# A change to a kernel

A Trainium2 kernel in raw Bass for eight cores. Each change is traced through the code before it is run; then its result is given, and at the end why.

## The inputs

From the reference program:

~~~python
D_MODEL = 2048
BATCH = 8
SEQ = 2048
DEPTH = 1
D_MIX = D_MODEL
HEAD_DIM = 64
D_ATTN = D_MIX // 2
N_Q_HEADS = D_ATTN // HEAD_DIM
N_KV_HEADS = 4
Q_PER_KV = N_Q_HEADS // N_KV_HEADS
D_KV = N_KV_HEADS * HEAD_DIM
WINDOW = 128
BLOCK = 128
ROPE_THETA = 10000.0
D_SSM = D_MIX - D_ATTN
SSM_GROUP = 16
N_SSM_GROUPS = D_SSM // SSM_GROUP
SSM_STATE = 64
D_IN = D_ATTN + 2 * D_KV + D_SSM
D_FF = ((8 * D_MODEL // 3 + 255) // 256) * 256
RMS_EPS = 1e-6
kernel_name = 'hymba_swa_sink_s5_sandwich_block'
def setup_inputs(seed: int = 0) -> dict:
    key = jax.random.key(seed)
    ks = jax.random.split(key, 24)
    f32 = jnp.float32
    def nrm(k, shape, scale):
        return jax.random.normal(k, shape, f32) * scale
    def gain(k, width):
        return 1.0 + nrm(k, (DEPTH, width), 0.05)
    G, N, P = N_SSM_GROUPS, SSM_STATE, SSM_GROUP
    x = nrm(ks[0], (BATCH, SEQ, D_MODEL), 1.0)
    positions = jnp.tile(jnp.arange(SEQ, dtype=jnp.int32)[None, :], (BATCH, 1))
    return {
        'x': x,
        'positions': positions,
        'g_pre_mix': gain(ks[1], D_MODEL),
        'w_in': nrm(ks[2], (DEPTH, D_MODEL, D_IN), D_MODEL ** -0.5),
        'sinks': nrm(ks[3], (DEPTH, N_Q_HEADS), 1.0),
        'a_re': -0.5 + nrm(ks[4], (DEPTH, G, N), 0.01),
        'a_im': math.pi * jnp.arange(N, dtype=f32)[None, None, :] + nrm(ks[5], (DEPTH, G, N), 0.01),
        'log_dt': jax.random.uniform(ks[6], (DEPTH, G), f32, math.log(1e-3), math.log(1e-1)),
        'b_re': nrm(ks[7], (DEPTH, G, N, P), (2 * P) ** -0.5),
        'b_im': nrm(ks[8], (DEPTH, G, N, P), (2 * P) ** -0.5),
        'c_re': nrm(ks[9], (DEPTH, G, P, N), (2 * N) ** -0.5),
        'c_im': nrm(ks[10], (DEPTH, G, P, N), (2 * N) ** -0.5),
        'd_skip': nrm(ks[11], (DEPTH, G, P), 1.0),
        'w_glu': nrm(ks[12], (DEPTH, D_SSM, D_SSM), D_SSM ** -0.5),
        'b_glu': nrm(ks[13], (DEPTH, D_SSM), 0.01),
        'g_attn_out': gain(ks[14], D_ATTN),
        'g_ssm_out': gain(ks[15], D_SSM),
        'w_o': nrm(ks[16], (DEPTH, D_MIX, D_MODEL), D_MIX ** -0.5),
        'g_post_mix': gain(ks[17], D_MODEL),
        'g_pre_ffn': gain(ks[18], D_MODEL),
        'w_gate': nrm(ks[19], (DEPTH, D_MODEL, D_FF), D_MODEL ** -0.5),
        'w_up': nrm(ks[20], (DEPTH, D_MODEL, D_FF), D_MODEL ** -0.5),
        'w_down': nrm(ks[21], (DEPTH, D_FF, D_MODEL), D_FF ** -0.5),
        'g_post_ffn': gain(ks[22], D_MODEL),
    }
~~~

## The kernel

This version passes the check below. Parts that the changes do not touch are left out, as marked.

~~~python
import sys
import math
import heapq
import numpy as np
from contextlib import ExitStack
import concourse.bass as bass
import concourse.mybir as mybir
from concourse.bass_utils import run_bass_kernel_spmd
F32 = mybir.dt.float32
BF16 = mybir.dt.bfloat16
I32 = mybir.dt.int32
AF = mybir.ActivationFunctionType
ALU = mybir.AluOpType
AX = mybir.AxisListType
BASE = 17408
GRAN = 32
ESZ = {F32: 4, BF16: 2, I32: 4}
N_SP_SEMS = 44
N_SW_SEMS = 24
TABLE_US = 1.4
SET_OF = {AF.Exp: (6, 0), AF.Ln: (6,), AF.Sin: (18,), AF.Silu: (18,), AF.Gelu_apprx_tanh: (11,), AF.Tanh: (0, 11, 18)}
SET_NAME = {0: "exp_and_others", 6: "natural_log_exp_and_others", 18: "silu_and_others", 11: "gelu_apprx_tanh_and_others"}
# ... lines 23 to 25 left out
    def __init__(self):
        self.deps = {}
        self.rdeps = []
        self.dma = False
        self.sem = None
        self.val = 0
        self.prev = None
        self.signal = False
        self.aset = None
        self.nb = 0
        self.load = None
class Eng:
    def __init__(self, P, name):
        self.P = P
        self.name = name
    def __getattr__(self, method):
        P, name = self.P, self.name
        def call(*args, **kw):
            return P.record(name, method, args, kw)
        return call
def _free(ap):
    n = 1
    for s, c in ap.ap[1:]:
        n *= c
    return n
def ap_bytes(ap):
    n = 1
    for s, c in ap.ap:
        n *= c
    return n * ESZ[ap.dtype]
class Prog:
# ... lines 57 to 63 left out
        self.prio = 0.0
        self.exp0 = False
        self.tag = ""
        self.V = Eng(self, "vector")
        self.A = Eng(self, "scalar")
        self.G = Eng(self, "gpsimd")
        self.T = Eng(self, "tensor")
# ... lines 71 to 112 left out
        op.prio = self.prio
# ... lines 114 to 125 left out
    def group(self):
        P = self
        class G:
            def __enter__(s):
                P.cur = P.begin("tensor")
                return P.cur
            def __exit__(s, *a):
                P.cur = None
        return G()
    def _dep(self, op, d, raw):
        if d is op:
            return
        if d.eng == op.eng and not d.dma:
            if op.eng == "tensor" or (not raw and not op.dma and not STRICT):
                op.deps.setdefault(d.idx, 0)
                return
        op.deps[d.idx] = 1
# ... lines 143 to 211 left out
    def record(self, eng, method, args, kw):
# ... lines 213 to 224 left out
        return op
    def dma(self, out, in_, q="sync", rk=(), wk=(), cast=False, **kw):
        op = self.begin(q)
        op.dma = True
        kw = dict(kw, out=out, in_=in_)
        op.calls.append(("dma_start", (), kw))
        self.track(op, (), kw, "dma")
        self.touch(op, [("d", k) for k in rk], 0xFF, False)
        self.touch(op, [("d", k) for k in wk], 0xFF, True)
        nb = max(ap_bytes(out), ap_bytes(in_))
        tr = kw.get("transpose")
        op.dur = (1.5 if tr else 0.6) if q == "sync" else 1.0
        op.nb = nb / (200.0 if tr else 250.0) / 1000.0
        return op
    def pick(self, st):
        return st[0]
# ... lines 241 to 330 left out
    def emit(self):
# ... lines 332 to 380 left out
        with ExitStack() as st:
            sems = {e: st.enter_context(nc.semaphore("es_" + e)) for e in self.order}
            for pl in pools.values():
                for s in pl:
                    sems[s] = st.enter_context(nc.semaphore("d_%s%d" % s))
# ... lines 386 to 412 left out
PE_SLACK = 0.6
SLACK = 0.2
SWITCH_PRIO = 400.0
STRICT = True
D = 2048
L = 2048
NT = 16
DFF = 5632
NFC = 44
EPS = 1e-6
INV2PI = 1.0 / (2.0 * math.pi)
TWO_PI = 2.0 * math.pi * (1.0 - 2e-7)
MAGIC = 12582912.0
KB = 1024
C_INVF = 0
C_SINK = 32
C_GSSM = 48
C_BGLU = 56
C_ARA = 64
C_AIA = 96
C_LDA = 128
C_KT = 160
C_DSK = 177
NSM = 241
GPRIO = 405.0
APR = 10.0
ADV = 0.0
LOOK = 2
def build_nc():
    nc = bass.Bass("TRN2", target_bir_lowering=False)
    def din(name, shape, dt=F32):
        return nc.dram_tensor(name, list(shape), dt, kind="ExternalInput").ap()
    def dscr(name, shape, dt):
        return nc.dram_tensor(name, list(shape), dt, kind="Internal").ap()
# ... lines 447 to 451 left out
    gvecs = din("gvecs", [5, D])
# ... lines 453 to 460 left out
    out = nc.dram_tensor("out", [L, D], F32, kind="ExternalOutput").ap()
    hscr = dscr("hscr", [L, D], F32)
    ffscr = dscr("ffscr", [1024, D], F32)
# ... lines 464 to 466 left out
    def sb(nm, off, shape, dt):
        cnt[0] += 1
        return nc.alloc_sbuf_tensor_at("%s.%d" % (nm, cnt[0]), list(shape), dt, offset=BASE + off)
    def cap(t, off, dims):
        return bass.AP(tensor=t, offset=off, ap=[list(d) for d in dims])
    P = Prog(nc)
    V, A, G, T = P.V, P.A, P.G, P.T
    with ExitStack() as st:
        ps = st.enter_context(nc.psum_tensor("ps", [128, 8, 512], F32))
        psb = ps[:, :, :].bitcast(BF16)
        XN = 0
        QO = 64 * KB
        KVO = 96 * KB
        WSO = 114 * KB
        SO = 146 * KB
        CO = 198 * KB
# ... lines 483 to 507 left out
        def col(n=1):
            c = scol[0]
            scol[0] = (c + 8) % 64
            return stat[:, c:c + n, 0]
# ... lines 512 to 515 left out
        P.prio = -1000.0
# ... lines 517 to 519 left out
        xs = [sb("xs", SO + 24 * KB + 4 * KB * i, [128, 2048], BF16) for i in range(2)]
        w_in_v = w_in.rearrange("(c p) n -> p c n", p=128)
        def load_w(slot, c0, rk=(), wk=()):
            for i in range(2):
                P.dma(ws[slot][:, 8 * i:8 * i + 8, :], w_in_v[:, 8 * i:8 * i + 8, c0:c0 + 512], q="gpsimd", rk=rk,
                      wk=[(k, i) for k in wk])
# ... lines 526 to 530 left out
        load_w(0, 1536, wk=("wu",))
        V.tensor_copy(out=identb[:, :], in_=idf[:, :])
        V.tensor_scalar(out=negib[:, :], in0=idf[:, :], scalar1=-1.0, scalar2=None, op0=ALU.mult)
# ... lines 534 to 537 left out
        V.tensor_reduce(out=ngs[:, :], in_=sm[:, C_SINK:C_SINK + 16].rearrange("p (a b) -> p a b", a=4), axis=AX.X,
                        op=ALU.max, negate=True)
        V.tensor_scalar(out=hb[:, :], in0=sm[:, C_BGLU:C_BGLU + 8], scalar1=0.5, scalar2=None, op0=ALU.mult)
        def rstd(r, ms, k=0):
            A.activation(out=r, in_=ms, func=AF.Ln, bias=epsb[:, k:k + 1])
            A.activation(out=r, in_=r, func=AF.Exp, scale=-0.5)
        def frac(dst, src, tmp):
            V.tensor_scalar(out=tmp, in0=src, scalar1=MAGIC, scalar2=MAGIC, op0=ALU.add, op1=ALU.subtract)
            V.tensor_tensor(out=dst, in0=src, in1=tmp, op=ALU.subtract)
# ... lines 547 to 566 left out
        P.prio = -500.0
        for tt in range(NT):
            xnorm(tt)
        load_w(1, 2048)
        P.prio = 50.0
# ... lines 572 to 574 left out
        V.tensor_copy(out=posf[:, :], in_=posi[:, :])
        V.tensor_tensor(out=rt0[:, :, :], in0=cap(posf, 0, [[16, 128], [1, 16], [0, 32]]),
                        in1=cap(sm, C_INVF, [[NSM, 128], [0, 16], [1, 32]]), op=ALU.mult)
        V.tensor_scalar(out=rt0[:, :, :], in0=rt0[:, :, :], scalar1=INV2PI, scalar2=None, op0=ALU.mult)
        frac(rt2[:, :, :], rt0[:, :, :], rt1[:, :, :])
        A.activation(out=rt0[:, :, :], in_=rt2[:, :, :], func=AF.Abs)
        A.activation(out=snT[:, :, 1, :], in_=rt2[:, :, :], func=AF.Sin, scale=TWO_PI)
        A.activation(out=snT[:, :, 0, :], in_=rt2[:, :, :], func=AF.Sin, scale=-TWO_PI)
        A.activation(out=cosT[:, :, :], in_=rt0[:, :, :], func=AF.Sin, scale=-TWO_PI, bias=pih[:, :])
        P.prio = -100.0
        PR = QO
# ... lines 586 to 590 left out
        LP = sb("LP", PR + 14336, [128, 2, 544], F32)
        TT_ = [sb("TT", PR + 18688 + 2304 * i, [128, 576], F32) for i in range(4)]
        Kst = sb("Kst", PR + 27904, [128, 8, 128], BF16)
        sv = [sb("sv", PR + 29952 + 128 * i, [128, 32], F32) for i in range(12)]
        RO = SO + 32 * KB
# ... lines 596 to 602 left out
        ARA, AIA, LDA = (sm[:, c:c + 32] for c in (C_ARA, C_AIA, C_LDA))
        dtA, marg, thp, nr, den, f1, f2, fre, fim, den2, f3, f4 = [s[:, :] for s in sv[:12]]
        dt_t, marg_t, thp_t, fre_t, fim_t = sv[0], sv[1], sv[2], sv[7], sv[8]
        A.activation(out=dtA, in_=LDA, func=AF.Exp)
        V.tensor_tensor(out=marg, in0=ARA, in1=dtA, op=ALU.mult)
        V.scalar_tensor_tensor(out=thp, in0=AIA, scalar=INV2PI, in1=dtA, op0=ALU.mult, op1=ALU.mult)
        t0, t1, t2, t3 = [cap(t, 0, [[576, 128], [32, 17], [1, 32]]) for t in TT_]
        kbc = cap(sm, C_KT, [[NSM, 128], [1, 17], [0, 32]])
        V.tensor_tensor(out=t0, in0=cap(marg_t, 0, [[32, 128], [0, 17], [1, 32]]), in1=kbc, op=ALU.mult)
        A.activation(out=t0, in_=t0, func=AF.Exp)
        V.tensor_tensor(out=t1, in0=cap(thp_t, 0, [[32, 128], [0, 17], [1, 32]]), in1=kbc, op=ALU.mult)
        frac(t1, t1, t2)
        V.tensor_copy(out=f8[:, :], in_=TT_[1][:, 512:544])
        V.tensor_copy(out=rho8[:, :], in_=TT_[0][:, 512:544])
        A.activation(out=t2, in_=t1, func=AF.Abs)
        A.activation(out=t3, in_=t1, func=AF.Sin, scale=TWO_PI)
        A.activation(out=t2, in_=t2, func=AF.Sin, scale=-TWO_PI, bias=pih[:, :])
        LPr = LP[:, 0, :].rearrange("p (k q) -> p k q", q=32)
        LPi = LP[:, 1, :].rearrange("p (k q) -> p k q", q=32)
        V.tensor_tensor(out=LPr, in0=t0, in1=t2, op=ALU.mult)
        V.tensor_tensor(out=LPi, in0=t0, in1=t3, op=ALU.mult)
        lre, lim = LP[:, 0, 288:320], LP[:, 1, 288:320]
        V.tensor_scalar(out=nr, in0=lre, scalar1=-1.0, scalar2=None, op0=ALU.add)
        V.tensor_tensor(out=den, in0=ARA, in1=ARA, op=ALU.mult)
        V.tensor_tensor(out=den2, in0=AIA, in1=AIA, op=ALU.mult)
        V.tensor_tensor(out=den, in0=den, in1=den2, op=ALU.add)
        V.reciprocal(out=den, in_=den)
        V.tensor_tensor(out=f1, in0=nr, in1=ARA, op=ALU.mult)
        V.tensor_tensor(out=f2, in0=lim, in1=AIA, op=ALU.mult)
        V.tensor_tensor(out=f1, in0=f1, in1=f2, op=ALU.add)
        V.tensor_tensor(out=fre, in0=f1, in1=den, op=ALU.mult)
        V.tensor_tensor(out=f3, in0=lim, in1=ARA, op=ALU.mult)
        V.tensor_tensor(out=f4, in0=nr, in1=AIA, op=ALU.mult)
        V.tensor_tensor(out=f3, in0=f3, in1=f4, op=ALU.subtract)
        V.tensor_tensor(out=fim, in0=f3, in1=den, op=ALU.mult)
        def v16(ap_):
            return ap_.rearrange("p (q n) -> p q n", n=16)
# ... lines 640 to 643 left out
        V.tensor_tensor(out=u0, in0=Br, in1=frb, op=ALU.mult)
        V.tensor_tensor(out=u1, in0=Bi, in1=fib, op=ALU.mult)
        V.tensor_tensor(out=v16(Bb[:, 0, :]), in0=u0, in1=u1, op=ALU.subtract)
        V.tensor_tensor(out=u0, in0=Bi, in1=frb, op=ALU.mult)
        V.tensor_tensor(out=u1, in0=Br, in1=fib, op=ALU.mult)
        V.tensor_tensor(out=v16(Bb[:, 1, :]), in0=u0, in1=u1, op=ALU.add)
        A.activation(out=Bh[:, :, :], in_=Bb[:, :, :], func=AF.Copy)
        A.activation(out=Cf[:, 1, :], in_=Cf[:, 1, :], func=AF.Copy, scale=-1.0)
        def prep(b):
            q0 = 4 * b
            def lk(ri, k0, nk):
                return cap(LP, 544 * ri + 32 * k0 + q0, [[1088, 128], [1, 4], [32, nk], [0, 16]])
            def bc(t, ri, nk):
                return cap(t, 512 * ri + 16 * q0, [[1024, 128], [16, 4], [0, nk], [1, 16]])
            def o(t, nk):
                return cap(t, 0, [[576, 128], [16 * nk, 4], [16, nk], [1, 16]])
            def oA(ri):
                return cap(A1s[b % 2], 128 * ri, [[1024, 128], [256, 4], [16, 8], [1, 16]])
            def oC(ri):
                return cap(CLs[b % 3], 144 * ri, [[1152, 128], [288, 4], [16, 9], [1, 16]])
# ... lines 664 to 692 left out
        def bank3():
            bk = pj[0] % 3
            pj[0] += 1
            return bk
        def proj_u(h):
            sl = ws[h % 2]
            for tb in range(4):
                for blk in range(4):
                    bk = bank3()
                    with P.group():
                        for c in range(16):
                            T.matmul(ps[:, bk, :], lhsT=sl[:, c, blk * 128:(blk + 1) * 128],
                                     rhs=xnT[:, c, tb * 512:(tb + 1) * 512], start=(c == 0), stop=(c == 15))
                    A.activation(out=ust[:, blk, :, tb * 64:(tb + 1) * 64],
                                 in_=ps[:, bk, :].rearrange("p (c j) -> p j c", j=8), func=AF.Copy)
            for blk in range(4):
                c0 = (4 * h + blk) * 128
                P.dma(uscr[:, c0:c0 + 128, :].rearrange("j p c -> p j c"), ust[:, blk, :, :], wk=[("u", 4 * h + blk)])
        RK = WSO + 16 * KB
        rbuf = []
        for o_ in (RK, RK + 3072):
# ... lines 714 to 718 left out
        nh_ = [0]
        def load_h(segs, rk=()):
            w = wh[nh_[0] % 2]
            nh_[0] += 1
            o_ = 0
            for c0, n in segs:
                P.dma(w[:, :, o_:o_ + n], w_in_v[:, :, c0:c0 + n], q="gpsimd", rk=rk)
                o_ += n
            return w
        def rope(bk, tt):
            rr, rA, rB = rbuf[tt % 2]
            A.activation(out=rr[:, :], in_=ps[:, bk, 0:256], func=AF.Copy)
            V.tensor_tensor(out=rA[:, :], in0=rr[:, :], in1=cap(cosT, tt * 32, [[512, 128], [0, 8], [1, 32]]), op=ALU.mult)
            rv = rB[:, :].rearrange("p (h t d) -> p h t d", t=2, d=32)
            pv = rr[:, :].rearrange("p (h t d) -> p h t d", t=2, d=32)
            for t_ in range(2):
                G.tensor_tensor(out=rv[:, :, t_, :], in0=pv[:, :, 1 - t_, :],
                                in1=cap(snT, tt * 64 + 32 * t_, [[1024, 128], [0, 4], [1, 32]]), op=ALU.mult)
        def proj_h(kind, w, i0=0):
            for tt in range(NT):
# ... lines 739 to 753 left out
                else:
                    E_ = G if i0 < 4 else V
# ... lines 756 to 768 left out
        def ssm_tab(q):
            y, k = ytmp[q % 2], ktmp[q % 2]
            tf, tb_ = tabF[q % 2], tabB[q % 2]
            A.activation(out=y[:, :], in_=ctab[:, :], func=AF.Copy, scale=f8[:, q:q + 1])
            G.tensor_scalar(out=k[:, :], in0=y[:, :], scalar1=MAGIC, scalar2=MAGIC, op0=ALU.add, op1=ALU.subtract)
            G.tensor_tensor(out=y[:, :], in0=y[:, :], in1=k[:, :], op=ALU.subtract)
            A.activation(out=k[:, :], in_=y[:, :], func=AF.Abs)
            A.activation(out=tf[:, 1, :], in_=y[:, :], func=AF.Sin, scale=TWO_PI)
            A.activation(out=tf[:, 0, :], in_=k[:, :], func=AF.Sin, scale=-TWO_PI, bias=pih[:, :])
            A.activation(out=tb_[:, 1, :], in_=y[:, :], func=AF.Sin, scale=TWO_PI)
            A.activation(out=tb_[:, 2, :], in_=y[:, :], func=AF.Sin, scale=-TWO_PI)
            A.activation(out=tb_[:, 0, :], in_=k[:, :], func=AF.Sin, scale=-TWO_PI, bias=pih[:, :])
        def ssm_pair(q):
# ... lines 782 to 787 left out
            AT, CL, KT, U = A1Ts[b8 % 3], CLs[b8 % 3], KTs[b8 % 3], uring[b8 % 2]
            tf, tb_ = tabF[q % 2], tabB[q % 2]
            pa, pb = pab[q % 2]
            R = Rb
# ... lines 792 to 833 left out
        zraw = [sb("zraw", SO + 32 * KB + 4096 * i, [128, 8, 256], BF16) for i in range(2)]
        zT = [sb("zT", SO + 16 * KB * (1 - h), [128, 8, 1024], BF16) for h in range(2)]
        wglu = [sb("wglu", o_, [128, 4, 1024], BF16) for o_ in (WSO, WSO + 24 * KB)]
        sgb = sb("sgb", SO + 48 * KB, [128, 512], F32)
        sqb = [sb("sqb", SO + 50 * KB + 1024 * i, [128, 512], BF16) for i in range(2)]
        def zconv():
            for b in range(8):
                zr = zraw[b % 2]
                P.dma(zr[:, :, :], zscr[:, b * 128:(b + 1) * 128, :].rearrange("j p c -> p j c"),
                      rk=[("z", b, j) for j in range(8)], wk=[("zr", b)])
                for h in range(2):
                    bk = 4 + 2 * h
                    with P.group():
                        for k in range(4):
                            T.matmul(ps[:, bk + k // 2, (k % 2) * 256:(k % 2) * 256 + 256], lhsT=identb[:, :],
                                     rhs=zr[:, 2 * k:2 * k + 2, h * 128:(h + 1) * 128], start=True, stop=True)
                    A.activation(out=zT[h][:, b, :].rearrange("p (c j) -> p c j", j=8),
                                 in_=ps[:, bk:bk + 2, :].rearrange("p a (j c) -> p c (a j)", c=128), func=AF.Gelu_apprx_tanh)
        def glu():
            n = 0
            for tb in range(4):
                zt = zT[tb // 2]
                zs = slice((tb % 2) * 512, (tb % 2) * 512 + 512)
                ts_ = slice(tb * 512, (tb + 1) * 512)
                for e8 in range(8):
                    bk = (0, 1, 4)[n % 3]
                    sg, sq = (sgb[:, :], ps[:, bk, :])[n % 2], sqb[n % 2]
                    n += 1
                    with P.group():
                        for c in range(8):
                            T.matmul(ps[:, bk, :], lhsT=wglu[c // 4][:, c % 4, e8 * 128:(e8 + 1) * 128], rhs=zt[:, c, zs],
                                     start=(c == 0), stop=(c == 7))
                    A.activation(out=sg, in_=ps[:, bk, :], func=AF.Tanh, scale=0.5, bias=hb[:, e8:e8 + 1])
                    V.scalar_tensor_tensor(out=M1[:, e8, ts_], in0=sg, scalar=1.0, in1=zt[:, e8, zs], op0=ALU.add,
                                           op1=ALU.mult)
                    if e8 % 4 == 0:
                        G.tensor_tensor(out=sq[:, :], in0=M1[:, e8, ts_], in1=M1[:, e8, ts_], op=ALU.mult)
                    else:
                        A.activation(out=sq[:, :], in_=M1[:, e8, ts_], func=AF.Square)
                    with P.group():
                        T.matmul(ps[:, 5, :], lhsT=onesb[:, :], rhs=sq[:, :], start=(e8 == 0), stop=(e8 == 7))
                rstd(rbc[:, :], ps[:, 5, :], 1)
# ... lines 876 to 878 left out
        AO = SO + 32 * KB
        Pb = [sb("Pb", o_, [128, 4, 2, 128], BF16) for o_ in (AO, AO + 2048, AO + 14 * KB)]
        PT = [sb("PT", AO + 4096 + 2048 * i, [128, 8, 128], BF16) for i in range(2)]
        attn = sb("attn", AO + 8192, [128, 1024], F32)
        anb = sb("anb", AO + 12288, [128, 1024], BF16)
        def attention(tt):
            tsl = slice(tt * 128, (tt + 1) * 128)
            s_ = ast[tt % 2]
            for a in range(2):
                for b in range(2):
                    j = 2 * a + b
                    rows = slice(64 * b, 64 * b + 64)
                    pb_, pt_ = Pb[(4 * tt + j) % 3], PT[j % 2]
                    sb0 = 2 + 2 * (j % 2) if tt >= LOOK else 2
                    with P.group():
                        for i in range(4):
                            T.matmul(ps[:, sb0 + i // 2, (i % 2) * 256:(i % 2) * 256 + 256], lhsT=qT[rows, 4 * a + i, tsl],
                                     rhs=kT[rows, a, tt * 128:tt * 128 + 256], start=True, stop=True)
                    sc = ps[:, sb0:sb0 + 2, :]
                    mx, nm = s_[:, j:j + 1], s_[:, 4 + j:5 + j]
                    V.tensor_reduce(out=mx, in_=sc, axis=AX.XY, op=ALU.max, negate=True)
                    V.tensor_scalar(out=nm, in0=mx, scalar1=0.125, scalar2=ngs[:, j:j + 1], op0=ALU.mult, op1=ALU.min)
                    A.activation(out=pb_[:, :, :, :].rearrange("p (a b) k q -> p a (b k q)", a=2), in_=sc, func=AF.Exp, bias=nm,
                                 scale=0.125)
                    G.affine_select(out=pb_[:, :, 0, :], in_=pb_[:, :, 0, :], pattern=[[0, 4], [1, 128]],
                                    compare_op=ALU.is_gt, fill=0.0, base=0, channel_multiplier=-1)
                    G.affine_select(out=pb_[:, :, 1, :], in_=pb_[:, :, 1, :], pattern=[[0, 4], [-1, 128]],
                                    compare_op=ALU.is_ge, fill=0.0, base=0, channel_multiplier=1)
                    P.dma(pt_[:, :, :], pb_[:, :, :, :].rearrange("p a b c -> p (a b c)"), transpose=True)
                    with P.group():
                        for i in range(4):
                            for kb in range(2):
# ... lines 911 to 914 left out
                V.tensor_tensor(out=sev, in0=sm[:, C_SINK + 8 * a:C_SINK + 8 * a + 8].rearrange("p (j i) -> p j i", j=2),
                                in1=cap(s_, 4 + 2 * a, [[48, 128], [1, 2], [0, 4]]), op=ALU.add)
                A.activation(out=se, in_=se, func=AF.Exp)
                po = ps[:, 6:8, 0:260].rearrange("p b (i d) -> p b i d", d=65)
                dn = s_[:, 24 + 8 * a:32 + 8 * a]
                V.tensor_tensor(out=dn.rearrange("p (j i) -> p j i", j=2), in0=po[:, :, :, 64], in1=sev, op=ALU.add)
                V.reciprocal(out=dn, in_=dn)
                V.tensor_tensor(out=attn[:, a * 512:(a + 1) * 512].rearrange("p (b i d) -> p b i d", b=2, d=64),
                                in0=po[:, :, :, 0:64], in1=cap(s_, 24 + 8 * a, [[48, 128], [4, 2], [1, 4], [0, 64]]), op=ALU.mult)
            ms, r = col(), col()
            A.activation(out=anb[:, :], in_=attn[:, :], func=AF.Square, scale=1.0 / 32.0, accum_out=ms)
            rstd(r, ms)
            A.activation(out=attn[:, :], in_=attn[:, :], func=AF.Copy, scale=r)
            G.tensor_tensor(out=anb[:, :], in0=attn[:, :], in1=gat[:, :], op=ALU.mult)
            P.dma(qT[:, :, tsl], anb[:, :], transpose=True)
        Wo = [sb("Wo", o_, [128, 2, 2048], BF16) for o_ in (0, 8 * KB, 16 * KB, 24 * KB, WSO + 8 * KB, WSO + 16 * KB, SO + 16 * KB,
                                                            SO + 24 * KB)]
        xr = sb("xr", SO, [128, 2048], F32)
        Ab = sb("Ab", SO + 8 * KB, [128, 2048], F32)
        gpm = sb("gpm", WSO, [128, 2048], F32)
        gpf = sb("gpf", WSO + 24 * KB, [128, 2048], F32)
        hn = sb("hn", SO + 48 * KB, [128, 2048], BF16)
        hnT = sb("hnT", 32 * KB, [128, 16, 2048], BF16)
        w_o_v = w_o.rearrange("(c p) n -> p c n", p=128)
        def load_wo(k):
            for i in range(2):
                P.dma(Wo[k][:, :, i * 1024:(i + 1) * 1024], w_o_v[:, 2 * k:2 * k + 2, i * 1024:(i + 1) * 1024], q="gpsimd",
                      rk=[("zr", b) for b in range(8)])
        junk = [sb("junk", CO + 4096 + 1024 * i, [128, 512], BF16) for i in range(2)]
        def oproj(tt):
            tsl = slice(tt * 128, (tt + 1) * 128)
            P.dma(xr[:, :], x[tt * 128:(tt + 1) * 128, :])
            ss = col(4)
            for cb in range(4):
                cs = slice(cb * 512, (cb + 1) * 512)
                for h in range(2):
                    with P.group():
                        for c in range(8 * h, 8 * h + 8):
                            l_ = qT[:, c, tsl] if c < 8 else M1[:, c - 8, tsl]
                            T.matmul(ps[:, cb % 2, :], lhsT=l_, rhs=Wo[c // 2][:, c % 2, cs], start=(c == 0), stop=(c == 15))
                A.activation(out=junk[cb % 2][:, :], in_=ps[:, cb % 2, :], func=AF.Square, scale=1.0 / math.sqrt(D),
                             accum_out=ss[:, cb:cb + 1])
                V.tensor_tensor(out=Ab[:, cs], in0=ps[:, cb % 2, :], in1=gpm[:, cs], op=ALU.mult)
            ms, r = col(), col()
            V.tensor_reduce(out=ms, in_=ss, axis=AX.X, op=ALU.add)
            rstd(r, ms)
            V.scalar_tensor_tensor(out=xr[:, :], in0=Ab[:, :], scalar=r, in1=xr[:, :], op0=ALU.mult, op1=ALU.add)
            P.dma(hscr[tsl, :], xr[:, :], wk=[("h", tt)])
            m2, r2 = col(), col()
            A.activation(out=hn[:, :], in_=xr[:, :], func=AF.Square, scale=1.0 / math.sqrt(D), accum_out=m2)
            rstd(r2, m2)
            V.scalar_tensor_tensor(out=hn[:, :], in0=xr[:, :], scalar=r2, in1=gpf[:, :], op0=ALU.mult, op1=ALU.mult)
            P.dma(hnT[:, :, tsl], hn[:, :], transpose=True)
        WA = [KVO, SO + 32 * KB]
        wgt = [sb("wgt", o_, [128, 16, 256], BF16) for o_ in WA]
        wup = [sb("wup", o_ + 8 * KB, [128, 16, 256], BF16) for o_ in WA]
        wdn = [sb("wdn", WA[i // 4] + 4 * KB * (i % 4), [128, 4, 512], BF16) for i in range(8)]
        gpo = sb("gpo", 16 * KB, [128, 2048], F32)
        ev = [sb("ev", 24 * KB + 2048 * i, [128, 512], F32) for i in range(4)]
        ho = [112 * KB, CO, CO + 2 * KB] + [114 * KB + 2 * KB * i for i in range(32)] + [2 * KB * i for i in range(8)] + [SO + 48 * KB]
        hid = [sb("hid", o_, [128, 1024], BF16) for o_ in ho]
        hf = sb("hf", 32 * KB, [128, 16, 1024], F32)
        hf2 = sb("hf2", 32 * KB, [128, 8, 2048], F32)
        hring = [sb("hring", o_, [128, 2048], F32) for o_ in [24 * KB] + [WSO + 8 * KB * i for i in range(4)] + [WA[0]]]
        wg_v = w_gate.rearrange("(c p) n -> p c n", p=128)
        wu_v = w_up.rearrange("(c p) n -> p c n", p=128)
        wd_v = w_down.rearrange("(f p) n -> p f n", p=128)
        nd = [0]
        ne = [0]
        fss = sb("fss", c1 + 1536, [128, 16, 4], F32)
        def gate_up(blk):
            for s in range(22):
                wg, wu = wgt[(s + blk) % 2], wup[(s + blk) % 2]
                P.dma(wg[:, :, :], wg_v[:, :, s * 256:(s + 1) * 256], q="gpsimd")
                P.dma(wu[:, :, :], wu_v[:, :, s * 256:(s + 1) * 256], q="gpsimd", wk=[("gu", blk, s)])
                for f in range(2):
                    fc = 2 * s + f
                    b0 = 4 * (fc % 2)
                    for k, w in ((0, wg), (2, wu)):
                        for tb in range(2):
                            t0_ = blk * 1024 + tb * 512
                            with P.group():
                                for c in range(16):
                                    T.matmul(ps[:, b0 + k + tb, :], lhsT=w[:, c, f * 128:(f + 1) * 128],
                                             rhs=hnT[:, c, t0_:t0_ + 512], start=(c == 0), stop=(c == 15))
                    for tb in range(2):
                        sg = ev[ne[0] % 4]
                        ne[0] += 1
                        A.activation(out=sg[:, :], in_=ps[:, b0 + tb, :], func=AF.Silu)
                        V.tensor_tensor(out=hid[fc][:, tb * 512:(tb + 1) * 512], in0=sg[:, :], in1=ps[:, b0 + 2 + tb, :],
                                        op=ALU.mult)
        def load_dn(f, cs):
            w = wdn[nd[0] % 8]
            nd[0] += 1
            P.dma(w[:, :, :], wd_v[:, 4 * f:4 * f + 4, cs], q="gpsimd")
            return w
        def down(blk):
            for db in range(4):
                cs = slice(db * 512, (db + 1) * 512)
                last = 5 if blk == 1 and db == 3 else 9
                for fq in range(last + 1):
                    chunk = [load_dn(f, cs) for f in (range(last, 11) if fq == last else (fq,))]
                    for t in range(8):
                        with P.group():
                            for k, w in enumerate(chunk):
                                for f4 in range(4):
                                    fc = 4 * (fq + k) + f4
                                    T.matmul(ps[:, t, :], lhsT=hid[fc][:, t * 128:(t + 1) * 128], rhs=w[:, f4, :],
                                             start=(fc == 0), stop=(fc == NFC - 1))
                        if fq != last:
                            continue
                        tt = 8 * blk + t
                        if blk == 0:
                            e_ = ev[ne[0] % 4]
                            ne[0] += 1
                            V.tensor_tensor(out=e_[:, :], in0=ps[:, t, :], in1=gpo[:, cs], op=ALU.mult)
                            P.dma(ffscr[t * 128:(t + 1) * 128, cs], e_[:, :], wk=[("f", t, db)])
                            A.activation(out=ps[:, t, :], in_=ps[:, t, :], func=AF.Square, scale=1.0 / math.sqrt(D),
                                         accum_out=fss[:, tt, db:db + 1])
                            continue
                        A.activation(out=junk[t % 2][:, :], in_=ps[:, t, :], func=AF.Square, scale=1.0 / math.sqrt(D),
                                     accum_out=fss[:, tt, db:db + 1])
                        V.tensor_tensor(out=hf2[:, t, cs], in0=ps[:, t, :], in1=gpo[:, cs], op=ALU.mult)
                        if db == 3:
                            epi1(t)
        def rs_of(tt):
            ms, r = col(), col()
            V.tensor_reduce(out=ms, in_=fss[:, tt, :], axis=AX.X, op=ALU.add)
            rstd(r, ms)
            return r
        def epi0(t):
            k = t % 2
            fb, hb2 = hf[:, 4 * k:4 * k + 4, 0:512], hf[:, 8 + 4 * k:12 + 4 * k, 0:512]
            rows = slice(t * 128, (t + 1) * 128)
            P.dma(fb, ffscr[rows, :].rearrange("p (a n) -> p a n", a=4), rk=[("f", t, db) for db in range(4)] + [("gu", 1, 3 + 2 * t)])
            P.dma(hb2, hscr[rows, :].rearrange("p (a n) -> p a n", a=4), rk=[("h", t)])
            r = rs_of(t)
            V.scalar_tensor_tensor(out=fb, in0=fb, scalar=r, in1=hb2, op0=ALU.mult, op1=ALU.add)
            P.dma(out[rows, :].rearrange("p (a n) -> p a n", a=4), fb)
        def epi1(t):
            tt = 8 + t
            h_ = hring[t % 6]
            rows = slice(tt * 128, (tt + 1) * 128)
            P.dma(h_[:, :], hscr[rows, :], rk=[("h", tt)])
            r = rs_of(tt)
            cs = slice(0, 1408)
            V.scalar_tensor_tensor(out=hf2[:, t, cs], in0=hf2[:, t, cs], scalar=r, in1=h_[:, cs], op0=ALU.mult, op1=ALU.add)
            P.dma(out[rows, cs], hf2[:, t, cs])
            cs = slice(1408, 2048)
            A.activation(out=hf2[:, t, cs], in_=hf2[:, t, cs], func=AF.Copy, scale=r)
            G.tensor_tensor(out=hf2[:, t, cs], in0=hf2[:, t, cs], in1=h_[:, cs], op=ALU.add)
            P.dma(out[rows, cs], hf2[:, t, cs])
        P.prio = 0.0
        proj_u(0)
        P.prio = 100.0
        proj_u(1)
        for b in range(3):
            P.prio = -90.0 if b == 0 else 5.0 + b
            prep(b)
        for q in range(32):
            P.prio = 10.0 + q
            ssm_pair(q)
            if q % 4 == 3 and q < 20:
                P.prio = q - 4.0
                prep(q // 4 + 3)
        V.memset(kT[:, :, 0:128], 0.0)
        V.memset(v1[:, 0, :, :], 0.0)
        V.memset(v1[:, 1:17, :, 64:65], 1.0)
        ur = [("ur", 1, j) for j in range(8)]
        P.prio = 200.0
        proj_h("v", load_h(((1280, 256),), ur))
        P.prio = 210.0
        proj_h("k", load_h(((1024, 256),), ur))
        for a in range(4):
            P.prio = 220.0 + 10 * a
            c0 = 512 * (a // 2) + 128 * (a % 2)
            proj_h("q", load_h(((c0, 128), (c0 + 256, 128))), 2 * a)
        P.prio = 255.0
        wgv = w_glu.rearrange("(c p) n -> p c n", p=128)
        for i in (1, 0):
            P.dma(wglu[i][:, :, :], wgv[:, 4 * i:4 * i + 4, :], q="gpsimd")
        P.prio = 215.0
        zconv()
        P.prio = 400.0
        P.dma(gat[:, :], gvecs[4:5, 0:1024].partition_broadcast(128))
        P.exp0 = True
        P.prio = GPRIO
        glu()
        for tt in range(LOOK):
            P.prio = 400.0 + APR * tt
            attention(tt)
        P.exp0 = False
        for k in range(8):
            load_wo(k)
        P.prio = 500.0
        P.dma(gpm[:, :], gvecs[1:2, :].partition_broadcast(128))
        P.dma(gpf[:, :], gvecs[2:3, :].partition_broadcast(128))
        for tt in range(NT):
            P.prio = 510.0 + 10 * tt - ADV
            if tt + LOOK < NT:
                attention(tt + LOOK)
            P.prio = 515.0 + 10 * tt
            oproj(tt)
        P.prio = 700.0
        P.dma(gpo[:, :], gvecs[3:4, :].partition_broadcast(128))
        P.prio = 800.0
        gate_up(0)
        down(0)
        P.prio = 900.0
        gate_up(1)
        P.prio = 1000.0
        for t in range(8):
            epi0(t)
        P.prio = 900.0
        down(1)
        ms_ = P.schedule()
        P.emit()
    return nc
def _host_layouts(inp):
    f32 = np.float32
    sm = np.zeros((128, NSM), f32)
    half = 32
    sm[:, C_INVF:C_INVF + 32] = (np.float32(10000.0) ** (-np.arange(half, dtype=f32) / np.float32(half))).astype(f32)[None, :]
    sm[:, C_SINK:C_SINK + 16] = inp["sinks"][0][None, :]
    sm[:, C_GSSM:C_GSSM + 8] = inp["g_ssm_out"][0].reshape(8, 128).T
    sm[:, C_BGLU:C_BGLU + 8] = inp["b_glu"][0].reshape(8, 128).T
    sm[:, C_KT:C_KT + 17] = np.concatenate([np.arange(7, -1, -1), np.arange(0, 9)]).astype(f32)[None, :]
    sm[:, C_DSK:C_DSK + 64] = np.tile(inp["d_skip"][0].T, (8, 1))
    a_re, a_im, ldt = inp["a_re"][0], inp["a_im"][0], inp["log_dt"][0]
    b2 = np.zeros((128, 2, 32, 16), f32)
    c2 = np.zeros((128, 2, 32, 16), f32)
    for b in range(2):
        rows = slice(64 * b, 64 * b + 64)
        sm[rows, C_ARA:C_ARA + 32] = a_re[b::2, :].T
        sm[rows, C_AIA:C_AIA + 32] = a_im[b::2, :].T
        sm[rows, C_LDA:C_LDA + 32] = np.broadcast_to(ldt[b::2][None, :], (64, 32))
        b2[rows, 0] = inp["b_re"][0][b::2].transpose(1, 0, 2)
        b2[rows, 1] = inp["b_im"][0][b::2].transpose(1, 0, 2)
        c2[rows, 0] = inp["c_re"][0][b::2].transpose(2, 0, 1)
        c2[rows, 1] = inp["c_im"][0][b::2].transpose(2, 0, 1)
    gv = np.zeros((5, D), f32)
    gv[0] = inp["g_pre_mix"][0]
# ... lines 1157 to 1160 left out
    return {
        "smalls": sm, "gvecs": gv, "ident": np.eye(128, dtype=f32),
        "ctab": np.broadcast_to(np.arange(256, dtype=f32)[None, :], (128, 256)).copy(),
        "b2": b2.reshape(128, 2, 512), "c2": c2.reshape(128, 2, 512),
# ... lines 1165 to 1168 left out
def kernel(**inputs):
    inp = {k: np.asarray(v) for k, v in inputs.items()}
    shared = _host_layouts(inp)
    nc = build_nc()
    in_maps = []
    for c in range(8):
        m = dict(shared)
        m["x"] = np.ascontiguousarray(inp["x"][c])
        m["pos"] = np.ascontiguousarray(inp["positions"][c].astype(np.int32).reshape(16, 128).T)
        in_maps.append(m)
    res = run_bass_kernel_spmd(nc, in_maps, core_ids=list(range(8)))
    return np.stack([np.asarray(r["out"], dtype=np.float32) for r in res.results], axis=0)
~~~

## The check

Each version is built for the chip and then run in the instruction-level simulator with its race detector on. The run must end, and the outputs must be finite and agree with the reference within bounds. A version can fail by a data race, a semaphore race, a deadlock, NaN or inf, wrong values, a read of memory that it has not written, or a refusal by the build. The simulator fills memory that was never written with NaN and refuses most reads of bytes that still belong to an earlier tile.

## Change 1, to the kernel above

~~~diff
--- before.py
+++ after.py
@@ -965,50 +965,106 @@
             rstd(r2, m2)
             V.scalar_tensor_tensor(out=hn[:, :], in0=xr[:, :], scalar=r2, in1=gpf[:, :], op0=ALU.mult, op1=ALU.mult)
             P.dma(hnT[:, :, tsl], hn[:, :], transpose=True)
-        WA = [KVO, SO + 32 * KB]
-        wgt = [sb("wgt", o_, [128, 16, 256], BF16) for o_ in WA]
-        wup = [sb("wup", o_ + 8 * KB, [128, 16, 256], BF16) for o_ in WA]
-        wdn = [sb("wdn", WA[i // 4] + 4 * KB * (i % 4), [128, 4, 512], BF16) for i in range(8)]
-        gpo = sb("gpo", 16 * KB, [128, 2048], F32)
-        ev = [sb("ev", 24 * KB + 2048 * i, [128, 512], F32) for i in range(4)]
-        ho = [112 * KB, CO, CO + 2 * KB] + [114 * KB + 2 * KB * i for i in range(32)] + [2 * KB * i for i in range(8)] + [SO + 48 * KB]
+        HT = 32 * KB
+        raw = [[sb("raw", o_, [128, 16, 256], BF16) for o_ in oo] for oo in ((96 * KB, 8 * KB), (96 * KB, 176 * KB))]
+        wsm = [[sb("wsm", o_, [128, 5, 8, 128], BF16) for o_ in oo] for oo in ((104 * KB, 16 * KB), (104 * KB, 184 * KB))]
+        xe = [[sb("xe", o_ * KB, [128, 8, 512], BF16) for o_ in oo] for oo in ((178, 186, 0), (0, 8, 16))]
+        wdn = [sb("wdn", o_ * KB, [128, 4, 512], BF16) for o_ in (176, 180, 184, 188, 96, 100, 104, 108)]
+        EVO = ((176, 26, 28, 30, 198, 200, 122, 124, 194, 196), (198, 200, 122, 124, 194, 196, 24, 26, 28, 30))
+        ev = [[sb("ev", o_ * KB, [128, 512], F32) for o_ in oo] for oo in EVO]
+        gpos = [sb("gpo", o_ * KB, [128, 2048], F32) for o_ in (24, 194)]
+        ho = [126 * KB + 2 * KB * i for i in range(25)] + [114 * KB + 2 * KB * i for i in range(4)]
+        ho += [HT + 4 * KB * i + 2 * KB for i in range(15)]
         hid = [sb("hid", o_, [128, 1024], BF16) for o_ in ho]
-        hf = sb("hf", 32 * KB, [128, 16, 1024], F32)
-        hf2 = sb("hf2", 32 * KB, [128, 8, 2048], F32)
-        hring = [sb("hring", o_, [128, 2048], F32) for o_ in [24 * KB] + [WSO + 8 * KB * i for i in range(4)] + [WA[0]]]
+        hf = sb("hf", HT, [128, 16, 1024], F32)
+        hfl = [sb("hfl", o_ * KB, [128, 4, 512], F32) for o_ in (0, 8, 16, 24)]
+        hring = [sb("hring", o_ * KB, [128, 4, 512], F32) for o_ in (96, 126, 134, 142, 150, 158)]
+        xscr = dscr("xscr", [128, 16, 1024], BF16)
         wg_v = w_gate.rearrange("(c p) n -> p c n", p=128)
         wu_v = w_up.rearrange("(c p) n -> p c n", p=128)
         wd_v = w_down.rearrange("(f p) n -> p f n", p=128)
-        nd = [0]
+        nd = [4]
         ne = [0]
         fss = sb("fss", c1 + 1536, [128, 16, 4], F32)
+        def hft(t):
+            return hf[:, 4 * t:4 * t + 4, 0:512] if t < 4 else hfl[t - 4][:, :, :]
+        def next_ev(blk, lo=0):
+            n = len(ev[blk]) - lo
+            ne[0] += 1
+            return ev[blk][lo + ne[0] % n][:, :]
+        XB = ((hnT[:, 0:8, 0:512], hnT[:, 0:8, 512:1024]), (hnT[:, 8:16, 0:512], hnT[:, 8:16, 512:1024]))
+        def xspill():
+            for i in range(4):
+                P.dma(xscr[:, 4 * i:4 * i + 4, :], hnT[:, 4 * i:4 * i + 4, 1024:2048], wk=[("xs", i)])
+        def xload():
+            for i in range(4):
+                P.dma(hnT[:, 4 * i:4 * i + 4, 0:1024], xscr[:, 4 * i:4 * i + 4, :], rk=[("xs", i)])
+        def xcomb(blk):
+            n1, n2, n3 = [t[:, :, :] for t in xe[blk]]
+            (b11, b12), (b21, b22) = XB
+            def half(o_, i0, i1, op):
+                for h in range(2):
+                    hs = slice(4 * h, 4 * h + 4)
+                    V.tensor_tensor(out=o_[:, hs, :], in0=i0[:, hs, :], in1=i1[:, hs, :], op=op)
+            half(n2, b11, b12, ALU.add)
+            half(b12, b12, b22, ALU.subtract)
+            half(n1, b21, b11, ALU.subtract)
+            half(b21, b21, b22, ALU.add)
+            half(n3, b11, b22, ALU.add)
+        pbk = [0]
+        def product(lhs, rhs):
+            bk = pbk[0] % 8
+            pbk[0] += 1
+            with P.group():
+                for c in range(8):
+                    T.matmul(ps[:, bk, :], lhsT=lhs(c), rhs=rhs[:, c, :], start=(c == 0), stop=(c == 7))
+            return ps[:, bk, :]
+        def unit(blk, u, w_v, s):
+            par = (u + blk) % 2
+            r, m = raw[blk][par], wsm[blk][par]
+            P.dma(r[:, :, :], w_v[:, :, s * 256:(s + 1) * 256], q="gpsimd", wk=[("gu", blk, u)])
+            a11, a21 = r[:, 0:8, 0:128], r[:, 0:8, 128:256]
+            a12, a22 = r[:, 8:16, 0:128], r[:, 8:16, 128:256]
+            V.tensor_tensor(out=m[:, 0, :, :], in0=a11, in1=a22, op=ALU.add)
+            V.tensor_tensor(out=m[:, 1, :, :], in0=a21, in1=a11, op=ALU.subtract)
+            V.tensor_tensor(out=m[:, 2, :, :], in0=a21, in1=a22, op=ALU.add)
+            V.tensor_tensor(out=m[:, 3, :, :], in0=a11, in1=a12, op=ALU.add)
+            G.tensor_tensor(out=m[:, 4, :, :], in0=a12, in1=a22, op=ALU.subtract)
+            n1, n2, n3 = xe[blk]
+            (b11, b12), (b21, b22) = XB
+            c21, c12, c11, c22 = [next_ev(blk) for _ in range(4)]
+            A.activation(out=c21, in_=product(lambda c: r[:, 8 + c, 128:256], n1), func=AF.Copy)
+            A.activation(out=c12, in_=product(lambda c: r[:, c, 0:128], b12), func=AF.Copy)
+            G.tensor_tensor(out=c11, in0=c21, in1=c12, op=ALU.add)
+            V.tensor_tensor(out=c11, in0=c11, in1=product(lambda c: m[:, 0, c, :], n3), op=ALU.add)
+            V.tensor_tensor(out=c21, in0=c21, in1=product(lambda c: m[:, 2, c, :], b11), op=ALU.add)
+            G.tensor_tensor(out=c22, in0=c11, in1=c21, op=ALU.subtract)
+            V.tensor_tensor(out=c12, in0=c12, in1=product(lambda c: m[:, 3, c, :], b22), op=ALU.add)
+            G.tensor_tensor(out=c11, in0=c11, in1=c12, op=ALU.subtract)
+            V.tensor_tensor(out=c22, in0=c22, in1=product(lambda c: m[:, 1, c, :], n2), op=ALU.add)
+            V.tensor_tensor(out=c11, in0=c11, in1=product(lambda c: m[:, 4, c, :], b21), op=ALU.add)
+            return c21, c12, c11, c22
         def gate_up(blk):
             for s in range(22):
-                wg, wu = wgt[(s + blk) % 2], wup[(s + blk) % 2]
-                P.dma(wg[:, :, :], wg_v[:, :, s * 256:(s + 1) * 256], q="gpsimd")
-                P.dma(wu[:, :, :], wu_v[:, :, s * 256:(s + 1) * 256], q="gpsimd", wk=[("gu", blk, s)])
-                for f in range(2):
-                    fc = 2 * s + f
-                    b0 = 4 * (fc % 2)
-                    for k, w in ((0, wg), (2, wu)):
-                        for tb in range(2):
-                            t0_ = blk * 1024 + tb * 512
-                            with P.group():
-                                for c in range(16):
-                                    T.matmul(ps[:, b0 + k + tb, :], lhsT=w[:, c, f * 128:(f + 1) * 128],
-                                             rhs=hnT[:, c, t0_:t0_ + 512], start=(c == 0), stop=(c == 15))
-                    for tb in range(2):
-                        sg = ev[ne[0] % 4]
-                        ne[0] += 1
-                        A.activation(out=sg[:, :], in_=ps[:, b0 + tb, :], func=AF.Silu)
-                        V.tensor_tensor(out=hid[fc][:, tb * 512:(tb + 1) * 512], in0=sg[:, :], in1=ps[:, b0 + 2 + tb, :],
-                                        op=ALU.mult)
+                if blk == 1 and s % 3 != 2 and s < 12:
+                    sv_ = P.prio
+                    P.prio = sv_ + 100.0
+                    epi0(2 * (s // 3) + s % 3, 2 * s)
+                    P.prio = sv_
+                sg = unit(blk, 2 * s, wg_v, s)
+                for g in sg:
+                    A.activation(out=g, in_=g, func=AF.Silu)
+                up = unit(blk, 2 * s + 1, wu_v, s)
+                for k, (f, t) in enumerate(((1, 0), (0, 1), (0, 0), (1, 1))):
+                    V.tensor_tensor(out=hid[2 * s + f][:, 512 * t:512 * t + 512], in0=sg[k], in1=up[k], op=ALU.mult)
         def load_dn(f, cs):
             w = wdn[nd[0] % 8]
             nd[0] += 1
             P.dma(w[:, :, :], wd_v[:, 4 * f:4 * f + 4, cs], q="gpsimd")
             return w
         def down(blk):
+            gpo = gpos[blk]
+            P.dma(gpo[:, :], gvecs[3:4, :].partition_broadcast(128))
             for db in range(4):
                 cs = slice(db * 512, (db + 1) * 512)
                 last = 5 if blk == 1 and db == 3 else 9
@@ -1025,16 +1081,15 @@
                             continue
                         tt = 8 * blk + t
                         if blk == 0:
-                            e_ = ev[ne[0] % 4]
-                            ne[0] += 1
-                            V.tensor_tensor(out=e_[:, :], in0=ps[:, t, :], in1=gpo[:, cs], op=ALU.mult)
-                            P.dma(ffscr[t * 128:(t + 1) * 128, cs], e_[:, :], wk=[("f", t, db)])
+                            e_ = next_ev(0, 4)
+                            V.tensor_tensor(out=e_, in0=ps[:, t, :], in1=gpo[:, cs], op=ALU.mult)
+                            P.dma(ffscr[t * 128:(t + 1) * 128, cs], e_, wk=[("f", t, db)])
                             A.activation(out=ps[:, t, :], in_=ps[:, t, :], func=AF.Square, scale=1.0 / math.sqrt(D),
                                          accum_out=fss[:, tt, db:db + 1])
                             continue
                         A.activation(out=junk[t % 2][:, :], in_=ps[:, t, :], func=AF.Square, scale=1.0 / math.sqrt(D),
                                      accum_out=fss[:, tt, db:db + 1])
-                        V.tensor_tensor(out=hf2[:, t, cs], in0=ps[:, t, :], in1=gpo[:, cs], op=ALU.mult)
+                        V.tensor_tensor(out=hft(t)[:, db, :], in0=ps[:, t, :], in1=gpo[:, cs], op=ALU.mult)
                         if db == 3:
                             epi1(t)
         def rs_of(tt):
@@ -1042,11 +1097,11 @@
             V.tensor_reduce(out=ms, in_=fss[:, tt, :], axis=AX.X, op=ALU.add)
             rstd(r, ms)
             return r
-        def epi0(t):
+        def epi0(t, u):
             k = t % 2
-            fb, hb2 = hf[:, 4 * k:4 * k + 4, 0:512], hf[:, 8 + 4 * k:12 + 4 * k, 0:512]
+            fb, hb2 = hf[:, 4 * k:4 * k + 4, 512:1024], hf[:, 8 + 4 * k:12 + 4 * k, 512:1024]
             rows = slice(t * 128, (t + 1) * 128)
-            P.dma(fb, ffscr[rows, :].rearrange("p (a n) -> p a n", a=4), rk=[("f", t, db) for db in range(4)] + [("gu", 1, 3 + 2 * t)])
+            P.dma(fb, ffscr[rows, :].rearrange("p (a n) -> p a n", a=4), rk=[("f", t, db) for db in range(4)] + [("gu", 1, u)] * (u > 0))
             P.dma(hb2, hscr[rows, :].rearrange("p (a n) -> p a n", a=4), rk=[("h", t)])
             r = rs_of(t)
             V.scalar_tensor_tensor(out=fb, in0=fb, scalar=r, in1=hb2, op0=ALU.mult, op1=ALU.add)
@@ -1055,15 +1110,14 @@
             tt = 8 + t
             h_ = hring[t % 6]
             rows = slice(tt * 128, (tt + 1) * 128)
-            P.dma(h_[:, :], hscr[rows, :], rk=[("h", tt)])
+            P.dma(h_[:, :, :], hscr[rows, :].rearrange("p (a n) -> p a n", a=4), rk=[("h", tt)])
             r = rs_of(tt)
-            cs = slice(0, 1408)
-            V.scalar_tensor_tensor(out=hf2[:, t, cs], in0=hf2[:, t, cs], scalar=r, in1=h_[:, cs], op0=ALU.mult, op1=ALU.add)
-            P.dma(out[rows, cs], hf2[:, t, cs])
-            cs = slice(1408, 2048)
-            A.activation(out=hf2[:, t, cs], in_=hf2[:, t, cs], func=AF.Copy, scale=r)
-            G.tensor_tensor(out=hf2[:, t, cs], in0=hf2[:, t, cs], in1=h_[:, cs], op=ALU.add)
-            P.dma(out[rows, cs], hf2[:, t, cs])
+            o_ = hft(t)
+            V.scalar_tensor_tensor(out=o_[:, 0:3, :], in0=o_[:, 0:3, :], scalar=r, in1=h_[:, 0:3, :], op0=ALU.mult, op1=ALU.add)
+            P.dma(out[rows, 0:1536].rearrange("p (a n) -> p a n", a=3), o_[:, 0:3, :])
+            A.activation(out=o_[:, 3, :], in_=o_[:, 3, :], func=AF.Copy, scale=r)
+            G.tensor_tensor(out=o_[:, 3, :], in0=o_[:, 3, :], in1=h_[:, 3, :], op=ALU.add)
+            P.dma(out[rows, 1536:2048], o_[:, 3, :])
         P.prio = 0.0
         proj_u(0)
         P.prio = 100.0
@@ -1116,16 +1170,18 @@
             P.prio = 515.0 + 10 * tt
             oproj(tt)
         P.prio = 700.0
-        P.dma(gpo[:, :], gvecs[3:4, :].partition_broadcast(128))
+        xcomb(0)
+        xspill()
         P.prio = 800.0
         gate_up(0)
+        P.prio = 790.0
+        xload()
+        P.prio = 850.0
+        xcomb(1)
+        P.prio = 800.0
         down(0)
         P.prio = 900.0
         gate_up(1)
-        P.prio = 1000.0
-        for t in range(8):
-            epi0(t)
-        P.prio = 900.0
         down(1)
         ms_ = P.schedule()
         P.emit()
~~~

### Trace

1. Hunks in order.
 - Tiles: `raw`, `wsm`, `xe`, `ev`, `gpos`, `wdn`, `ho`/`hid`, `hfl`, `hring` get new offsets; DRAM `xscr` is new; `nd` starts at 4.
 - New helpers `hft`, `next_ev`, `xspill`, `xload`, `xcomb`, `product`, `unit`. PSUM bank is `pbk[0] % 8`.
 - `gate_up` runs 44 units per block and calls `epi0` for eight values of s in block 1.
 - `down` loads its own `gpo`; block 1 writes `hft(t)`.
 - `epi0(t, u)` uses columns 512:1024 of `hf`; `epi1` uses 3-D views with a 1536/512 split.
 - Driver: `xcomb(0)`, `xspill()`, then `xload()` and `xcomb(1)` between `gate_up(0)` and `down(0)`.

2. Does the algebra hold? With A the transposed weight, a11 is (f0,k0), a21 is (f1,k0), a12 is (f0,k1), a22 is (f1,k1). `xcomb` makes n2=b11+b12, then b12:=b12-b22, n1=b21-b11, then b21:=b21+b22, n3=b11+b22. Each overwritten operand is last needed in its original form before its overwrite: n2 reads old b12, n1 reads old b21, and b22 and b11 never change.
 In `unit`: c21=M4=a22·n1, c12=M3=a11·(b12-b22), c11=M3+M4, then +M1. c21+=M2 gives C21. c22=c11-c21=M1+M3-M2. c12+=M5 gives C12. c11-=c12 gives M1+M4-M5. c22+=M6 gives C22, and c11+=M7 gives C11. All four are Strassen's results. The return order c21, c12, c11, c22 meets `((1, 0), (0, 1), (0, 0), (1, 1))` as (f,t). Correct.

3. Sizes in KB: raw 8, wsm 5·8·128·2 = 10, xe 8, ev 2, hid 2, wdn 4, gpos 8. Block 0 gate_up holds xe 178-194 and 0-8; raw 96-104 and 8-16; wsm 104-114 and 16-26; ev 176-178, 26-32, 198-202, 122-126, 194-198; hid 126-176, 114-122, and 34+4i for i<15. The `ho` count is 25+4+15 = 44. None overlap; `junk` is at 202-204, above ev.

4. Do `hid[29..43]` destroy live activations? hnT chunk c occupies 32+4c, its tokens 1024-2047 the upper 2 KB. So `hid[29+i]` replaces the second-block half of chunk i. `xspill()` comes first in program order and copies `hnT[:, 4i:4i+4, 1024:2048]`; first overwrite is at s=14. `xload` brings the copy into tokens 0:1024 after all of `gate_up(0)`, with `rk=[("xs", i)]` matching `wk=[("xs", i)]`. Both sides are bf16 and [128,4,1024]. The SBUF ordering rests on `track`, which is left out; the program order it receives is right.

5. Was anything live under `xe[0]`, written at priority 700? 0-8 is `Wo[0]`, and 178-194 is the attention scratch. The last `attention` call is at tt=13 and the last `oproj` at tt=15, both recorded earlier. Closed.

6. Transition to down(0): `xcomb(1)` writes 0-24, over block 0's xe/raw/wsm, whose readers are recorded already. `gpos[0]` takes 24-32, beside xe[1] and over ev entries 26-30. `next_ev(0, 4)` picks only index 4 to 9: 198, 200, 122, 124, 194, 196. wdn uses 176-192 and 96-112. hid and xe[1] remain intact. The old ev[0] at 176 is excluded too.

7. gate_up(1): raw 96-104 and 176-184, wsm 104-114 and 184-194, ev 194-202, 122-126, 24-32, xe 0-24. No overlap. The first unit has par=(0+1)%2=1, at 176 and 184, after wdn readers. A gate unit takes four ev slots and its up unit four more; consecutive indices modulo 10 give eight distinct slots, so `sg` survives until the hid products.

8. epi0 inside gate_up(1): s=0,1,3,4,6,7,9,10 give t=0..7, all eight rows once. `fb` and `hb2` use the upper 2 KB of hf rows 0-15, which are hid[29..43] plus the spare sixteenth row. down(0) has read those; block 1 writes hid[29] only at s=14, after s=10. The `("f", t, db)` keys, `("h", t)` and `fss` rows 0-7 were all recorded earlier.

9. Can the key `("gu", 1, u)` form a cycle? At s=1, u=2, and epi0 reads key ("gu",1,2) before `unit(blk, 2, ...)` writes it. If that touch has any effect, the later weight load waits for the epilogue load. That epilogue load depends on earlier operations only. The edge still points forward in recorded order, so no cycle. `touch` on an unwritten key is left out; no failure can be derived from it.

10. down(1): `gpos[1]` at 194-202 replaces ev tiles whose readers are recorded. `hft(0..3)` uses lower halves of chunks 0-15 and `hft(4..7)` uses 0-32; activations and xe[1] are dead by then. hid uses upper halves, so db writes do not touch it.

11. Does an early `epi1(t)` overwrite something later t still reads? In db=3, last=5, so the final groups read hid[20..43], whose first slot is 126+40=166. hring[1..5] covers 126-166, ending exactly there. hring[0] is 96-104, which is wdn[4] and wdn[5]. Loads before the final chunk: 4+44+33+5 = 86, and 86%8=6, so the chunk of six holds slots 6,7,0,1,2,3. Slots 4 and 5 are free. t=6 reuses hring[0] after epi1(0), and t=7 reuses hring[1] after epi1(1). The `nd = [4]` start is what makes this fit.

12. PSUM: each product is a complete group of eight matmuls, start at c==0 and stop at c==7, one 512-column bank. It is evaluated as an argument, so `P.cur` is None again before the consumer is recorded. Ten outputs are not needed at once: each product has one reader right after it. down's open accumulations in banks 0-7 are recorded with no product between them.

13. Operand legality: every V add takes one PSUM input and one SBUF input, which the Trainium skill's PSUM page allows. The G operations use only `c11`, `c21`, `c12`, `c22`, `m` and `r`, all in SBUF. Start partitions are all 0. The fp32-to-bf16 weight load is on gpsimd, where casts are legal; xspill and xload do not cast on sync. `out[rows, 0:1536]` with a=3 matches `o_[:, 0:3, :]`. No use of removed `hf2`, `WA` or an outer `gpo` remains in the printed code.

14. Numerics: sums of weights and of activations are rounded to bf16 once more, and C11 and C22 combine terms with cancellation. Products and combinations stay fp32. Unit-scale data keeps magnitudes within a small factor, so gate and up error grows by perhaps two to three over plain bf16, with the residual `h` path untouched. The bound is not stated; this is the remaining doubt.

15. Weighing: no step found an overlap, cycle, unwritten read or illegal operand. The riskiest access is `hring[0]` over wdn slots 4 and 5 beside the last chunk, closed by `nd = [4]` and 86%8=6. The forecast is a pass, with extra rounding as the likeliest way to be wrong.

Verdict before the run: it passes the check (chance of passing: 82 in 100).

### Result

The version passed the check.

## Why change 1 passed

A near version read memory that it had not written, or went out of bounds:

~~~text
RuntimeError: Attempt to read data for sbuf tensor xe.148_190 (id: 153) accessed memory that's potentially conflicting with
  - gpo.179_221 (line 469, 
~~~

From that version to this one:

~~~diff
--- before.py
+++ after.py
@@ -971,7 +971,7 @@
         xe = [[sb("xe", o_ * KB, [128, 8, 512], BF16) for o_ in oo] for oo in ((178, 186, 0), (0, 8, 16))]
         wdn = [sb("wdn", o_ * KB, [128, 4, 512], BF16) for o_ in (176, 180, 184, 188, 96, 100, 104, 108)]
-        EVO = ((176, 198, 200, 122, 124, 26, 28, 30, 194, 196), (198, 200, 122, 124, 194, 196, 24, 26, 28, 30))
+        EVO = ((176, 26, 28, 30, 198, 200, 122, 124, 194, 196), (198, 200, 122, 124, 194, 196, 24, 26, 28, 30))
         ev = [[sb("ev", o_ * KB, [128, 512], F32) for o_ in oo] for oo in EVO]
-        gpos = [sb("gpo", o_ * KB, [128, 2048], F32) for o_ in (0, 194)]
+        gpos = [sb("gpo", o_ * KB, [128, 2048], F32) for o_ in (24, 194)]
         ho = [126 * KB + 2 * KB * i for i in range(25)] + [114 * KB + 2 * KB * i for i in range(4)]
         ho += [HT + 4 * KB * i + 2 * KB for i in range(15)]
@@ -1082,5 +1082,5 @@
                         tt = 8 * blk + t
                         if blk == 0:
-                            e_ = next_ev(0, 1)
+                            e_ = next_ev(0, 4)
                             V.tensor_tensor(out=e_, in0=ps[:, t, :], in1=gpo[:, cs], op=ALU.mult)
                             P.dma(ffscr[t * 128:(t + 1) * 128, cs], e_, wk=[("f", t, db)])
~~~

The tight place is `down(0)`. `xcomb(1)` is recorded before it and leaves block 1's `xe` tiles at 0-24 KB. `gate_up(1)` reads them only after it. Everything `down(0)` writes must therefore stay out of 0-24.

The passing line is `gpos = [... for o_ in (24, 194)]`. The 8 KB gain tile takes 24-32, just above `xe[1]`.

That range covers `ev[0]` entries 26, 28 and 30. `EVO` puts those at indices 1 to 3, and `next_ev(0, 4)` cycles through indices 4 to 9 only: 198, 200, 122, 124, 194, 196. Index 0, at 176, is also skipped, because `wdn` uses 176-180.

The near version had `(0, 194)`, so `down(0)` loaded `gpo` over 0-8, where `xe[1][0]` (`n1`) lies. The message names a read of an `xe` tile conflicting with `gpo`. The pair is `xe[1][0]` and `gpos[0]`: `sb` numbers tiles in order of creation, and two more `xe`, eight `wdn` and twenty `ev` tiles lie between them, which gives the 31 from 148 to 179. The first product of `unit` in block 1 reads `n1`. Ordering cannot help, since the data is replaced between its write and its read. The code gives the overlap; the stated check and the message give the refusal. On a chip the near version would likely multiply by gain bytes (not run).

The trace in hindsight. Step 6 decided it: `gpos[0]` at 24-32 stays beside `xe[1]`, and `next_ev(0, 4)` avoids the gain tile. Step 11's count, 4+44+33+5 = 86 and 86%8 = 6, is right.

- Step 12, "Ten outputs": a unit calls `product` seven times.
- Step 13, "every V add takes one PSUM input and one SBUF input": the V additions into `m` and those in `xcomb` read two SBUF inputs, which is also legal.
- Step 13, G operations "use only" the `c` tiles, `m` and `r`: `epi1` also uses `o_` and `h_`, both SBUF.

Steps 4 and 9 rested on left-out `track` and `touch`. Step 14's error growth was a guess. The pass settles these doubts for the simulator's check only.

To carry over. When tiles are packed at fixed offsets and a next phase's operands are prepared early, list every write recorded between their preparation and last read, including gain tiles and ring entries, and check that each byte range misses them.
